# A change to a kernel

A Trainium2 kernel in raw Bass. Each change is traced through the code before it is run; then its result is given, and at the end why.

## The inputs

From the reference program:

~~~python
D_MODEL = 1024
BATCH = 1
SEQ = 256
DEPTH = 1
D_MIX = D_MODEL
ATTN_WIDTH = D_MIX // 2
CONV_WIDTH = D_MIX - ATTN_WIDTH
N_HEADS = 8
HEAD_DIM = ATTN_WIDTH // N_HEADS
CONV_KERNEL = 31
MOBA_BLOCK = 256
MOBA_TOPK = 3
Q_CHUNK = 64
ROPE_THETA = 10000.0
D_FF = -(-8 * D_MODEL // (3 * 256)) * 256
EPS = 1e-6
D_IN = 3 * ATTN_WIDTH + 2 * CONV_WIDTH
DEPTH_2 = 2
CHUNK = 64
HEAD_DIM_2 = 64
D_FF_2 = 2816
Q_BLOCK = 128
DSA_Q_BLOCK = 32
A_HEADS = D_MODEL // (4 * HEAD_DIM_2)
A_VDIM = 2 * HEAD_DIM_2
B_HEADS = D_MODEL // (2 * HEAD_DIM_2)
IDX_HEADS = 8
IDX_DIM = 32
TOPK_MAX = 256
C_HEADS = D_MODEL // HEAD_DIM_2
C_LEFT_CHUNKS = 8
MAX_REL = 256
REL_TABLE = MAX_REL + CHUNK
MIX_WIDTH = A_HEADS * A_VDIM + B_HEADS * HEAD_DIM_2
EVEN_SIZES = (2 * A_HEADS * HEAD_DIM_2, 2 * A_HEADS * HEAD_DIM_2, A_HEADS * A_VDIM,
              B_HEADS * HEAD_DIM_2, B_HEADS * HEAD_DIM_2, B_HEADS * HEAD_DIM_2,
              IDX_HEADS * IDX_DIM, IDX_DIM, IDX_HEADS)
def setup_inputs(seed=0):
    out = dict(first_inputs(seed))
    for name, value in second_inputs(seed + 1).items():
        if name != "x":
            out[name + "_2"] = value
    return out
def setup_inputs(seed=0):
    import zlib
    import numpy as np
    out = dict(_drawn_inputs(seed))
    spreads = {}
    factors = {'q_norm_g': 7.378,
     'k_norm_g': 6.8,
     'even_subln_2': 64.0,
     'odd_rel_bias_2': 4.661,
     'glu_b': 2.872,
     'conv_ln_g': 3.061,
     'norm2_g': 3.788,
     'norm_g_2': 3.266}
    for name, (base, spread) in spreads.items():
        noise = np.random.default_rng([zlib.crc32(name.encode()), seed]).standard_normal(out[name].shape)
        drawn = base * np.exp(spread * noise) if base else spread * noise
        out[name] = __import__('jax').numpy.asarray(drawn.astype(out[name].dtype))
    for name, factor in factors.items():
        out[name] = (out[name] * factor).astype(out[name].dtype)
    return out
~~~

## The kernel

This version passes the check below. Parts that the changes do not touch are left out, as marked.

~~~python
import math
from contextlib import ExitStack
import numpy as np
import concourse.bass as bass
from concourse import mybir
F32 = mybir.dt.float32
F32R = mybir.dt.float32r
ALU = mybir.AluOpType
ACT = mybir.ActivationFunctionType
AX = mybir.AxisListType
P = 128
S = 256
T = S // P
D = 1024
KT = D // P
FF = 2816
UC = 256
UNIT = KT * UC
# ... lines 19 to 21 left out
RAWS = 3
SLOTS = 6
# ... lines 24 to 47 left out
def build(nc, a, out, phases):
    stack = ExitStack()
    with stack:
        def sb(name, shape, dt=F32):
            return stack.enter_context(nc.sbuf_tensor(name, shape, dt))
        def sem(name):
            return stack.enter_context(nc.semaphore(name))
        raw = sb("raw", [P, RAWS, UNIT])
        w_hi = sb("w_hi", [P, SLOTS, UNIT], F32R)
        w_lo = sb("w_lo", [P, SLOTS, UNIT], F32R)
        x_sb = sb("x_sb", [P, T, D])
        t_both = sb("t_both", [P, KT, 2, S], F32R)
        t_hi, t_lo = t_both[:, :, 0, :], t_both[:, :, 1, :]
# ... lines 61 to 65 left out
        st = sb("st", [P, 160])
        ident = sb("ident", [P, P])
# ... lines 68 to 75 left out
        psum = stack.enter_context(nc.psum_tensor("psum", [P, 8, 512], F32))
        bank = [psum[:, i, :] for i in range(8)]
        def wv(at, *shape):
            n = int(np.prod(shape))
            v = ws[:, at:at + n]
            if len(shape) == 1:
                return v
            names = "abcd"[:len(shape)]
# ... lines 84 to 89 stand in the diff
        f_b = wv(2048, 2, 2, S)
        yg = wv(7168, T, D)
        p_rows, w_rows = wv(9216, P)[0:a["param_rows"].shape[0], :], wv(9344, P)[0:4 * TAPS, :]
        lam_in, qk_g = wv(9472, 256), wv(9728, 2, 64)
        g_line, ones = wv(7168, D)[0:1, :], wv(8192, P)[0:1, :]
        qsq = wv(2304, 512)
        s_buf, p_buf, pt_buf = wv(0, 2, 384), wv(768, 2, 384), wv(1536, 2, 384)
# ... lines 97 to 100 left out
        def attention_plan(heads, q, k, v, o, mask, h0, bias=False):
            return dict(heads=heads, q=q, k=k, v=v, o=o, mask=mask, h0=h0, bias=bias, scale=1.0 if bias else 0.125,
                        nmax=st[:, 80:80 + 2 * heads], sum=st[:, 112:112 + 2 * heads])
# ... lines 104 to 110 left out
        for ph in phases:
# ... lines 112 to 136 left out
            elif ph["which"] == "even":
# ... lines 138 to 157 left out
                def turned(c0, qk, i):
                    tile_rows = lambda t: qk[:, :, 2 * i:2 * i + 2, t * P:(t + 1) * P].rearrange("p u c s -> p c u s")
                    return [(w, c0 + HW * t + UC * i, UC, ("rope", 64, tile_rows(t), t)) for t in range(T)]
# ... lines 161 to 167 left out
            else:
# ... lines 169 to 183 left out
                ph["pairs"] = [0, 2]
                ph["units"] = ([(w, 2 * D + UC * i, UC, ("v", v[:, i % 2, HW * (i // 2):HW * (i // 2 + 1)].rearrange("p (a s) -> p a s", a=2)))
                                for i in range(4)]
                               + [(w, D * kind + UC * i, UC, ("c",)) for i in range(4) for kind in range(2)])
                ph["w_out"] = a["odd_w_out_2"][0]
            ph["views"] = V
        raw_in = [sem(f"raw_in{i}") for i in range(RAWS)]
# ... lines 191 to 200 stand in the diff
        summed0 = sem("summed0")
        yg_done = sem("yg_done")
        glu_ok = sem("glu_ok")
        tap_made = sem("tap_made")
        tap_added = sem("tap_added")
        spread_ok = sem("spread_ok")
        p_mixed = sem("p_mixed")
# ... lines 208 to 213 left out
        hi_done = sem("hi_done")
        lo_done = sem("lo_done")
        unit_used = sem("unit_used")
        pair_half = sem("pair_half")
        consts_set = sem("consts_set")
# ... lines 219 to 223 left out
        rstd_ready = sem("rstd_ready")
        xn_ready = sem("xn_ready")
        x_T = sem("x_T")
        t_hi_ok = sem("t_hi_ok")
        t_lo_ok = sem("t_lo_ok")
# ... lines 229 to 283 left out
        for ph in phases:
# ... lines 285 to 289 left out
            elif ph["kind"] == "mix":
                ph["r0"] = n_rope
                ph["half_at"] = {j: n_pairs + i + 1 for i, j in enumerate(ph.get("pairs", []))}
# ... lines 293 to 298 left out
                        continue
                    b = ph["bank"][j]
                    uses[b] += 1
                    ph["left"].append(uses[b])
                n_units += len(ph["units"]) + 4
            ph["after"] = n_units
            ph["lo0"] = n_lo
# ... lines 306 to 312 stand in the diff
        N_UNITS = n_units
        for ph, following in zip(phases, phases[1:]):
            ph["xb"] = (0, 2) if following["kind"] == "ffn" else (6, 4)
            if ph["kind"] == "edge":
                following["edge"] = ph
                ph["lend"] = following.get("which") == "even"
            else:
                ph["next"], following["early"] = following, ph["kind"] == "ffn"
# ... lines 321 to 327 left out
        def raw_view(n, w, by_rows=False):
            v = raw[:, n % RAWS, 0:KT * w]
            return v.rearrange("p (r n) -> p r n", r=2) if by_rows else v.rearrange("p (k n) -> p k n", k=KT)
        def halves_of(b):
            v = psum[:, b:b + 2, :]
            return v[:, :, 0:S], v[:, :, S:2 * S]
        def item_done(ph, j):
            return (pair_half, ph["half_at"][j]) if j in ph["half_at"] else (unit_used, ph["n0"] + j + 1)
# ... lines 336 to 341 stand in the diff
        ACT_CT, ACT_PE, DVE_PE = 1, 3, 2
        SINGLES = 11
        PE_TAPS = {ACT_PE: range(20, TAPS), DVE_PE: range(27, TAPS)}
        PIECES = [(ct, tap, min(tap + 4, TAPS)) for ct in (ACT_PE, DVE_PE) for tap in range(PE_TAPS[ct].start, TAPS, 4)]
        DVE_TAPS = [(tap, 0) for tap in range(11)]
        for n in (3, 2, 5, 3, 2, 2, 9, 5, 3, 5, 8):
            for i in range(n):
# ... lines 349 to 352 left out
        def _(sp):
            def load(n, src, width=UC, by_rows=False, turn=0):
                if n >= RAWS:
                    sp.wait_ge(lo_done, n - RAWS + 1 + SLOTS * turn)
                sp.dma_start(raw_view(n, width, by_rows), src).then_inc(raw_in[n % RAWS], 16)
            for t in range(T):
                sp.dma_start(x_sb[:, t, :], a["x"][0, t * P:(t + 1) * P, :]).then_inc(x_in[t], 16)
            for ph in phases:
                n = ph["n0"]
                if ph["kind"] == "mix":
                    for w, c0, width, _ in ph["units"]:
                        if n == 0:
                            src = col_src(w, c0)
                            sp.dma_start(raw_view(0, UC)[:, 0:KT // 2, :], src[:, 0:KT // 2, :]).then_inc(half_in, 16)
                            sp.dma_start(raw_view(0, UC)[:, KT // 2:KT, :], src[:, KT // 2:KT, :]).then_inc(raw_in[0], 16)
# ... lines 368 to 386 left out
        def _(act):
            seen = {}
            def nx(s, k=1):
                seen[id(s)] = seen.get(id(s), 0) + k
                return seen[id(s)]
            cur = [0]
            def split_hi(n, width=UC, turn=0):
# ... lines 394 to 397 left out
                nc.scalar.activation(w_hi[:, n % SLOTS, 0:w], raw[:, n % RAWS, 0:w], ACT.Copy).then_inc(hi_done, 1)
# ... lines 399 to 402 left out
            def first_half():
                act.wait_ge(half_in, 16)
                nc.scalar.activation(w_hi[:, 0, 0:UNIT // 2], raw[:, 0, 0:UNIT // 2], ACT.Copy).then_inc(half_hi, 1)
            def second_half():
                act.wait_ge(raw_in[0], 16)
                nc.scalar.activation(w_hi[:, 0, UNIT // 2:UNIT], raw[:, 0, UNIT // 2:UNIT], ACT.Copy).then_inc(hi_done, 1)
                cur[0] = 1
            def square_mean(out, x, accum):
                nc.scalar.activation(out, x, ACT.Square, scale=D ** -0.5, accum_out=accum).then_inc(sq_done, 1)
                nx(sq_done)
            def edge_stats(ph, t, between=None):
# ... lines 414 to 435 left out
                if ending:
                    act.dma_start(out[0, P:2 * P, 0:512], x_sb[:, 1, 0:512]).then_inc(out_done, 16)
                    act.wait_ge(x_ready, nx(x_ready))
                    act.dma_start(out[0, P:2 * P, 512:1024], x_sb[:, 1, 512:1024]).then_inc(out_done, 16)
                    return
                if ph["g"] is None:
                    act.wait_ge(x_ready, nx(x_ready))
                    act.dma_start(out[0, 0:P, :], x_sb[:, 0, :]).then_inc(out_done, 16)
                    return
                if ph["take"] == "post":
                    act.wait_ge(sq_done, seen[id(sq_done)])
                for h in range(1 if ph["take"] == "input" else 2):
                    if h:
                        act.wait_ge(x_ready, nx(x_ready))
                    hv, i = slice(h * 512, (h + 1) * 512), 12 + 2 * t + h
                    square_mean(junk[:, t, hv], x_sb[:, t, hv], st[:, i:i + 1])
            def edge_turned(ph, t):
                if ph["g"] is None:
                    return
                for half in range(2):
# ... lines 456 to 475 stand in the diff
                    nc.scalar.activation(p_col, bank[2][:, 0:p_col.shape[1]], ACT.Copy).then_inc(params_ok, 1)
                    nc.scalar.activation(tap_col, bank[3][:, 0:4 * TAPS], ACT.Copy).then_inc(params_ok, 1)
                    act.wait_ge(params_ok, 2)
                    return
                if not ph["early"]:
                    edge_stats(ph, 0)
                    split_to(ph["after"] + 2)
                edge_turned(ph, 0)
                if ph["take"] == "post" and not ph["early"]:
# ... lines 485 to 492 left out
            def ffn(ph):
                n0, c0 = ph["n0"], PARTS * ph["f"]
                def chunk(c, turn=0):
                    s, k = n0 + 3 * c - 1, WIDE * ph["f"] + c - 1
                    act.wait_ge(unit_used, s + 1 + turn * SLOTS)
                    nc.scalar.activation(f_b[:, 0, :, :], halves_of(4)[1], ACT.Copy).then_inc(gate_part, 1)
# ... lines 499 to 503 left out
                    nc.scalar.activation(f_b[:, 1, :, :], halves_of(6)[1], ACT.Copy).then_inc(up_part, 1)
# ... lines 505 to 507 left out
                    nc.scalar.activation(f_hi[:, c % 2, :], f_p[:, c % 2, :], ACT.Copy).then_inc(prodhi_done, 1)
# ... lines 509 to 512 left out
                def first_hi(c):
                    act.wait_ge(f_T, 4 * ph["f"] + 1 + c)
                    nc.scalar.activation(f_hi[:, c, :], bank[4 + 2 * c][:, :], ACT.Copy).then_inc(prodhi_done, 1)
                def last_silu(t):
# ... lines 517 to 520 left out
                    ts = slice(t * UC, (t + 1) * UC)
                    nc.scalar.activation(f_s[:, 0, ts], bank[4 + t][:, 0:UC], ACT.Silu).then_inc(silu_done, 1)
# ... lines 523 to 547 left out
            def keep_rope(role, b):
# ... lines 549 to 551 left out
                src = bank[b][:, 0:n]
                if role[3] is not None and role[1] == 64 and len(role[2].shape) == 4:
                    src = src.rearrange("p (c u s) -> p c u s", c=2, u=2)
                elif role[0] != "tail":
                    src = src.rearrange("p (a s) -> p a s", a=2)
                nc.scalar.activation(role[2], src, ACT.Copy).then_inc(rope_kept, 1)
# ... lines 558 to 562 left out
            def keep_pt(L, h):
# ... lines 564 to 566 left out
                nc.scalar.activation(pt_buf[:, h % 2, :], bank[5][:, 0:384], ACT.Copy).then_inc(pt_kept, 1)
            def keep_mixed(L, pair):
# ... lines 569 to 571 left out
                nc.scalar.activation(pt_buf[:, pair % 2, :], bank[5][:, 0:384], ACT.Copy).then_inc(pt_kept, 2)
            def keep_sums(b, inv):
                act.wait_ge(sums_T, nx(sums_T))
                nc.scalar.activation(inv, bank[b][:, :], ACT.Copy).then_inc(sums_kept, 1)
# ... lines 576 to 583 left out
            def mix_first(ph):
# ... lines 585 to 595 left out
                def taps(n):
                    for tap in range(made[0], made[0] + n):
                        for i, ct in enumerate((ACT_CT, ACT_PE)):
# ... lines 599 to 601 left out
                            src, w = V["hpad"][:, ct, at:at + S], tap_col[:, 4 * at + ct:4 * at + ct + 1]
# ... lines 603 to 647 left out
                nc.scalar.activation(st[:, 22:24], st[:, 20:22], ACT.Exp).then_inc(lam_exp, 1)
# ... lines 649 to 686 left out
                for g in range(2):
# ... lines 688 to 692 left out
                    nc.scalar.activation(t_hi[:, 4 + 2 * g:6 + 2 * g, :], V["z"][:, 2 * g:2 * g + 2, :], ACT.Copy).then_inc(t_hi_ok, 1)
                split_to(ph["after"] + 1)
            def mix_even(ph):
# ... lines 696 to 705 left out
                def squares(g):
                    act.wait_ge(o_done, L["h0"] + 4 * g + 4)
                    for t in range(T):
                        for q in range(2):
                            i = 32 + 4 * g + 2 * t + q
                            nc.scalar.activation(V["oa1"][g][:, t, q * P:(q + 1) * P], L["o"](4 * g + 2 * q, t), ACT.Square, scale=P ** -0.5,
                                                 accum_out=st[:, i:i + 1]).then_inc(qsq_ok, 1)
# ... lines 713 to 778 left out
            def group_hi(g, b, L=None, scaled=False):
# ... lines 780 to 785 left out
                if g < 2:
                    nc.scalar.activation(f_hi[:, g, :], bank[b][:, :], ACT.Copy).then_inc(t_hi_ok, 1)
                else:
                    nc.scalar.activation(t_hi[:, 2 * g:2 * g + 2, :], bank[b].rearrange("p (a s) -> p a s", a=2), ACT.Copy).then_inc(t_hi_ok, 1)
            def mix_odd(ph):
# ... lines 791 to 799 left out
                def part(i):
                    n, b, g, kind, c = half_of(ph, i)
                    if c:
                        act.wait_ge(unit_used, n + 1)
                    else:
                        act.wait_ge(first_half_done, 2 * g + kind + 1)
                    if i >= 2:
                        act.wait_ge(qk_kept, i - 1)
                    nc.scalar.activation(V["part"][:, i % 2, :], bank[b][:, S:2 * S], ACT.Copy, scale=1.0 if kind else 0.125).then_inc(qk_part, 1)
# ... lines 809 to 833 left out
            act.dma_start(g_line, phases[0]["g"].unsqueeze(0)).then_inc(line_in, 16)
            act.dma_start(ident[:, :], a["ident_tab"]).then_inc(ident_in, 16)
# ... lines 836 to 845 left out
        def _(pool):
            seen = {}
            def nx(s, k=1):
                seen[id(s)] = seen.get(id(s), 0) + k
                return seen[id(s)]
            nc.gpsimd.memset(minus_half[:, :], -0.5).then_inc(consts_set, 1)
            nc.gpsimd.memset(mean_w[:, :], 1.0 / HW).then_inc(consts_set, 1)
            pool.wait_ge(consts_set, 2)
            def inv_root(v):
                pool.wait_ge(ms_ready, nx(ms_ready))
                nc.gpsimd.tensor_tensor(v, v, minus_half[:, 0:1].broadcast_to([P, v.shape[1]]), ALU.pow).then_inc(rstd_ready, 1)
# ... lines 857 to 864 left out
            pool.dma_start(subln[:, :], a["even_subln_2"][0, :].partition_broadcast(P)).then_inc(setup_in[2], 16)
            posts = [ph for ph in phases if ph.get("take") == "post"]
            n_post = 0
            pres = [ph for ph in phases[1:] if ph.get("g") is not None]
            n_pre = 0
            def next_rows(post):
                if post and n_post < len(posts):
# ... lines 872 to 878 stand in the diff
                v = L["sum"][:, 2 * h:2 * h + 2]
                for t, (lo, hi) in enumerate(((0, 128), (128, 384))):
                    ins = nc.gpsimd.tensor_scalar(p_buf[:, h % 2, lo:hi], p_buf[:, h % 2, lo:hi], v[:, t:t + 1], None, ALU.mult)
                ins.then_inc(p_pooled, 1)
            for ph in phases:
                if ph.get("take") == "input":
                    pass
                elif ph["kind"] == "edge":
                    for t in range(T):
                        if ph["take"] == "post":
                            inv_root(st[:, 8 + t:9 + t])
                        if ph["g"] is not None:
                            inv_root(st[:, 2 + t:3 + t])
# ... lines 892 to 895 left out
                elif ph["kind"] == "mix" and ph["which"] == "first":
# ... lines 897 to 911 left out
                    def build(n):
                        cols = tap_col.rearrange("p (k c) -> p k c", c=4)
                        for p in range(built[0], built[0] + n):
# ... lines 915 to 918 left out
                            nc.gpsimd.tensor_tensor(V["diag"][:, 4 * (p % 2):4 * (p % 2) + hi - lo, :],
                                                    ident[:, :].unsqueeze(1).broadcast_to(shape),
                                                    cols[:, lo:hi, ct:ct + 1].broadcast_to(shape), ALU.mult).then_inc(diag_made, 1)
# ... lines 922 to 924 left out
                    pool.wait_ge(ident_in, 16)
# ... lines 926 to 967 left out
        def _(pe):
            seen = {}
            def nx(s, k=1):
                seen[id(s)] = seen.get(id(s), 0) + k
                return seen[id(s)]
# ... lines 973 to 976 left out
            def w_cols(n, width=UC):
                v = [w[:, n % SLOTS, 0:KT * width].rearrange("p (k n) -> p k n", k=KT) for w in (w_hi, w_lo)]
                return v
            fresh = [0]
            def by_channels(n, b, turn=0):
                pe.wait_ge(lo_done, n + 1 + turn * SLOTS)
                wh, wl = w_cols(n)
                for c in range(2):
                    for k in range(KT):
                        mm = three(bank[b][:, c * S:(c + 1) * S], wh[:, k, c * P:(c + 1) * P], wl[:, k, c * P:(c + 1) * P],
                                   t_hi[:, k, :], t_lo[:, k, :], k == 0, k == KT - 1)
# ... lines 988 to 1008 stand in the diff
                pe.wait_ge(hi_done, n + 1)
                for c in range(2):
                    o, cs = bank[b][:, c * S:(c + 1) * S], slice(c * P, (c + 1) * P)
                    for k in range(KT):
                        nc.tensor.matmul(o, wh[:, k, cs], t_hi[:, k, :], start=k == 0, stop=False)
                        nc.tensor.matmul(o, wh[:, k, cs], t_lo[:, k, :], start=False, stop=False)
                    if c == 0:
                        pe.wait_ge(lo_done, n + 1)
                    for k in range(KT):
# ... lines 1018 to 1024 stand in the diff
                    tile_ready(0, k)
                    nc.tensor.matmul(out, t_hi[:, k, ts], wh(k), start=k == 0, stop=False)
                    nc.tensor.matmul(out, t_lo[:, k, ts], wh(k), start=False, stop=False)
                return lambda ks=range(KT): [nc.tensor.matmul(out, t_hi[:, k, ts], wl(k), start=False, stop=k == KT - 1) for k in ks]
            def first_tile_pair(n, b):
                pe.wait_ge(hi_done, n + 2)
                finish = low_weights_last(bank[b][:, :], slice(0, P), lambda k: pair_cols(w_hi, n, k), lambda k: pair_cols(w_lo, n, k))
                pe.wait_ge(lo_done, n + 2)
                finish()
            def first_tile(n, b, at):
                pe.wait_ge(hi_done, n + 1)
                wh, wl = w_cols(n)
                finish = low_weights_last(bank[b][:, at:at + UC], slice(0, P), lambda k: wh[:, k, :], lambda k: wl[:, k, :])
                pe.wait_ge(lo_done, n + 1)
                finish()
            def by_tokens_tile(n, b, t, width=UC, at=None):
                pe.wait_ge(lo_done, n + 1)
                wh, wl = w_cols(n, width)
                ts = slice(t * P, (t + 1) * P)
# ... lines 1044 to 1048 left out
            def by_channels_wide(n, b, turn=0, low_first=False):
                pe.wait_ge(lo_done, n + 1 + turn * SLOTS)
                wh, wl = w_cols(n)
                def high():
                    for c in range(2):
                        for k in range(KT):
                            mm = nc.tensor.matmul(bank[b + c][:, :], wh[:, k, c * P:(c + 1) * P], t_both[:, k, :, :].rearrange("p a s -> p (a s)"),
                                                  start=k == 0 and not low_first, stop=k == KT - 1 and low_first, skip_group_check=low_first)
                    return mm
                def low():
                    for c in range(2):
                        for k in range(KT):
                            mm = nc.tensor.matmul(bank[b + c][:, 0:S], wl[:, k, c * P:(c + 1) * P], t_hi[:, k, :],
                                                  start=k == 0 and low_first, stop=k == KT - 1 and not low_first, skip_group_check=low_first)
                    return mm
# ... lines 1064 to 1066 left out
            def by_channels_half(n, b, c, between=None):
                wh, wl = w_cols(n)
# ... lines 1069 to 1082 left out
            def by_tokens_pair(n, b, t, between=None, width=UC, ks=range(KT)):
                pe.wait_ge(lo_done, n + 2)
                ts = slice(t * P, (t + 1) * P)
# ... lines 1086 to 1092 left out
            def first_pair_turning(n, b, turns, ahead):
                pe.wait_ge(hi_done, n + 2)
                finish = low_weights_last(bank[b][:, :], slice(0, P), lambda k: pair_cols(w_hi, n, k), lambda k: pair_cols(w_lo, n, k))
                pe.wait_ge(lo_done, n + 2)
# ... lines 1097 to 1099 left out
            def by_halves(n, lh, ll, t):
                pe.wait_ge(lo_done, n + 1)
                wh, wl = [w[:, n % SLOTS, :].rearrange("p (r n) -> p r n", r=2) for w in (w_hi, w_lo)]
# ... lines 1103 to 1107 left out
            def by_rows(n, lh, ll, first=False, last=False, turn=0, tiles=range(T), rs=range(2), hs=range(2)):
                pe.wait_ge(lo_done, n + 1 + turn * SLOTS)
                wh, wl = [w[:, n % SLOTS, :].rearrange("p (r n) -> p r n", r=2) for w in (w_hi, w_lo)]
                for r in rs:
                    for t in tiles:
                        for h in hs:
                            mm = three(bank[2 * t + h][:, :], lh(r, t), ll(r, t), wh[:, r, h * 512:(h + 1) * 512],
                                       wl[:, r, h * 512:(h + 1) * 512], first and r == 0, last and r == 1)
                if 1 not in rs:
                    pass
                elif T - 1 in tiles:
                    mm.then_inc(unit_used, 1)
                elif last:
                    mm.then_inc(summed0, 1)
            def edge(ph):
# ... lines 1123 to 1142 stand in the diff
                pe.wait_ge(setup_in[0], 16 * 2)
                for b, v in enumerate((p_rows, w_rows)):
                    n = v.shape[0]
                    nc.tensor.transpose(bank[2 + b][:, 0:n], v, ident[0:n, 0:n]).then_inc(params_T, 1)
            def keep_running(b, n):
                for _ in range(n):
                    nc.tensor.matmul(bank[b][:, 0:P], mean_w[:, :], mean_w[:, :], start=True, stop=True)
            def turn_x(ph, t):
                if ph["g"] is None:
                    return
                for k in range(KT):
                    if k % 4 == 0:
                        pe.wait_ge(xn_ready, nx(xn_ready))
                    mm = nc.tensor.transpose(bank[ph["xb"][t] + k // 4][:, (k % 4) * P:(k % 4 + 1) * P],
                                             xn[:, t, k * P:(k + 1) * P], ident[:, :])
                    if k % 4 == 3:
                        mm.then_inc(x_T, 1)
            def ffn(ph):
                n0, c0 = ph["n0"], PARTS * ph["f"]
                def down(n, c, part, turn=0, halves=False, **how):
                    pe.wait_ge(prodlo_done, c0 + part + 1 + turn * 2)
# ... lines 1164 to 1168 left out
                def turn_f(part, b):
                    pe.wait_ge(prod_done, 1 + c0 + part + 1)
# ... lines 1171 to 1224 left out
            def first_four(ph, b0, b1, width=UC, then=None, ahead=2):
# ... lines 1226 to 1232 left out
                first_pair_turning(n0 + 2, b1[0], lambda: turn_x(ph["edge"], 1), ahead).then_inc(pair_half, 1)
# ... lines 1234 to 1305 left out
            def group_rows(ph, lo0, u, t, rs=range(2), hs=range(2)):
                pe.wait_ge(t_lo_ok, lo0 + u + 1)
                if u < 2:
                    part = lambda f: lambda r, t: f[:, u, r * S + t * P:r * S + (t + 1) * P]
                    hi, lo = part(f_hi), part(f_lo)
                else:
                    part = lambda f: lambda r, t: f[:, 2 * u + r, t * P:(t + 1) * P]
                    hi, lo = part(t_hi), part(t_lo)
                by_rows(ph["n0"] + len(ph["units"]) + u, hi, lo, first=u == 0, last=u == 3, tiles=(t,), rs=rs, hs=hs)
            def mix_even(ph):
# ... lines 1316 to 1329 left out
                def turned(u):
                    r = seen.get(id(roped), 0) - r0
                    if r >= 2:
                        pe.wait_ge(rope_kept, r0 + r - (r < 5))
                    turn_rope(V, units[u][3], rope_bank(r))
# ... lines 1335 to 1363 left out
                def values(h):
                    if h % 4 == 0:
                        u = (10, 13)[h // 4 - 2]
                        pe.wait_ge(bank_free[ph["bank"][u]], left[u])
                        pe.wait_ge(t_lo_ok, lo0 + h // 4 - 1)
# ... lines 1369 to 1427 left out
            def mix_odd(ph):
# ... lines 1429 to 1432 left out
                def half(i, between=None):
                    n, b, g, kind, c = half_of(ph, i)
                    pe.wait_ge(lo_done, n + 1)
# ... lines 1436 to 1445 left out
                def values(h):
                    if h >= 8 and h % 4 == 0:
                        pe.wait_ge(t_lo_ok, lo0 + h // 4 - 1)
# ... lines 1449 to 1486 left out
            def mix_first(ph):
# ... lines 1488 to 1505 left out
                def turned(u):
                    r = seen.get(id(roped), 0)
                    if r >= 1:
                        pe.wait_ge(rope_kept, r)
                    turn_rope(V, units[u][3], 7)
# ... lines 1511 to 1587 left out
                pe.wait_ge(rstd_ready, ph["rstd"])
# ... lines 1589 to 1609 left out
        def _(dve):
            seen = {}
            def nx(s, k=1):
                seen[id(s)] = seen.get(id(s), 0) + k
                return seen[id(s)]
# ... lines 1615 to 1622 left out
            def split_lo(n, width=UC, turn=0):
                dve.wait_ge(hi_done, n + 1 + turn * SLOTS)
                w = KT * width
                nc.vector.tensor_tensor(w_lo[:, n % SLOTS, 0:w], raw[:, n % RAWS, 0:w], w_hi[:, n % SLOTS, 0:w].bitcast(F32),
                                        ALU.subtract).then_inc(lo_done, 1)
# ... lines 1628 to 1631 left out
            def split_pieces(n, pieces):
                for i in pieces:
                    dve.wait_ge(hi_done, n + 1)
                    at = slice(i * UNIT // 4, (i + 1) * UNIT // 4)
                    ins = nc.vector.tensor_tensor(w_lo[:, n % SLOTS, at], raw[:, n % RAWS, at], w_hi[:, n % SLOTS, at].bitcast(F32), ALU.subtract)
                if i == 3:
                    ins.then_inc(lo_done, 1)
                    cur[0] = n + 1
            def edge_x(ph, t, between=None, late=None, early=None):
                take = ph["take"]
# ... lines 1642 to 1650 left out
                def post_gain(h):
                    hv = slice(h * 512, (h + 1) * 512)
                    nc.vector.scalar_tensor_tensor(out=yg[:, t, hv], in0=bank[2 * t + h], scalar=ph["scale"],
                                                   in1=g_row[:, hv], op0=ALU.mult, op1=ALU.mult).then_inc(yg_done, 1)
                if take == "add":
                    for h in range(2):
                        hv = slice(h * 512, (h + 1) * 512)
                        nc.vector.tensor_tensor(x_sb[:, t, hv], bank[2 * t + h], x_sb[:, t, hv], ALU.add).then_inc(x_ready, 1)
                    nx(x_ready, 2)
                elif take == "post":
# ... lines 1661 to 1671 left out
                    dve.wait_ge(rstd_ready, nx(rstd_ready))
                    dve.wait_ge(yg_done, nx(yg_done, 2))
                    for h in range(2):
                        hv = slice(h * 512, (h + 1) * 512)
                        nc.vector.scalar_tensor_tensor(out=x_sb[:, t, hv], in0=yg[:, t, hv], scalar=st[:, 8 + t:9 + t],
                                                       in1=x_sb[:, t, hv], op0=ALU.mult, op1=ALU.add).then_inc(x_ready, 1)
# ... lines 1678 to 1691 left out
                dve.wait_ge(rstd_ready, nx(rstd_ready))
                for h in range(2):
                    hv = slice(h * 512, (h + 1) * 512)
                    nc.vector.scalar_tensor_tensor(out=xn[:, t, hv], in0=g_pre[:, hv], scalar=st[:, 2 + t:3 + t],
                                                   in1=x_sb[:, t, hv], op0=ALU.mult, op1=ALU.mult).then_inc(xn_ready, 1)
            def edge_turned(ph, t):
                if ph["g"] is None:
                    return
                for half in range(2):
                    dve.wait_ge(t_hi_ok, nx(t_hi_ok))
                    ks, ts = slice(4 * half, 4 * half + 4), slice(t * P, (t + 1) * P)
                    nc.vector.tensor_tensor(t_lo[:, ks, ts], bank[ph["xb"][t] + half].rearrange("p (k s) -> p k s", k=4),
                                            t_hi[:, ks, ts].bitcast(F32), ALU.subtract).then_inc(t_lo_ok, 1)
            def input_edge(ph):
                def mean_square(t):
                    dve.wait_ge(x_in[t], 16)
                    hv, i = slice(512, 1024), 13 + 2 * t
                    link(nc.vector.tensor_tensor_reduce(out=junk[:, t, hv], in0=x_sb[:, t, hv], in1=x_sb[:, t, hv], scale=1.0 / D, scalar=0.0,
                                                        op0=ALU.mult, op1=ALU.add, accum_out=st[:, i:i + 1]))
# ... lines 1711 to 1755 stand in the diff
                    edge_x(ph, 0)
                edge_turned(ph, 0)
                if ph["take"] == "add" and not ph["early"]:
                    split_to(ph["after"] + 2)
                    edge_x(ph, 1, lambda: split_to(ph["after"] + 3))
                    split_to(ph["after"] + 4)
                elif ph["take"] == "post" and not ph["early"]:
                    edge_x(ph, 1, lambda: split_to(cur[0] + 1))
                    split_to(ph["after"] + 4)
                elif ph["take"] == "post" and ph["g"] is not None:
# ... lines 1766 to 1773 left out
            def ffn(ph):
                n0, c0 = ph["n0"], PARTS * ph["f"]
                def chunk(c, turn=0):
# ... lines 1777 to 1786 left out
                    nc.vector.tensor_tensor(halves(f_p[:, b, :]), f_b[:, 1, :, :], halves(f_s[:, b, :]), ALU.mult).then_inc(prod_done, 1)
# ... lines 1788 to 1792 left out
                def last_prod(t):
                    dve.wait_ge(silu_done, c0 + CHUNKS + t)
                    ts = slice(t * UC, (t + 1) * UC)
                    nc.vector.tensor_tensor(f_p[:, 0, ts], bank[4 + t][:, UC:2 * UC], f_s[:, 0, ts], ALU.mult).then_inc(prod_done, 1)
                def last_lo(t):
                    dve.wait_ge(prodhi_done, c0 + CHUNKS + t)
                    nc.vector.tensor_tensor(tile_of(f_lo[:, 0, :], t), bank[4 + t][:, 0:S].rearrange("p (c s) -> p c s", c=2),
                                            tile_of(f_hi[:, 0, :], t).bitcast(F32), ALU.subtract).then_inc(prodlo_done, 1)
# ... lines 1801 to 1805 left out
                def first_lo(c):
                    dve.wait_ge(prodhi_done, c0 + 1 + c)
                    nc.vector.tensor_tensor(f_lo[:, c, :], bank[4 + 2 * c][:, :], f_hi[:, c, :].bitcast(F32), ALU.subtract).then_inc(prodlo_done, 1)
# ... lines 1809 to 1863 left out
            def maxima(L, h):
# ... lines 1865 to 1870 left out
                for t, (lo, hi) in enumerate(((0, 128), (128, 384))):
                    c = 2 * h + t
                    ins = nc.vector.tensor_tensor_reduce(
                        out=s_buf[:, h % 2, lo:hi], in0=s[:, lo:hi], in1=L["mask"](h, t),
                        scale=L["row_scale"](h, t) if "row_scale" in L else -L["scale"],
# ... lines 1876 to 1888 left out
            def mix_first(ph):
# ... lines 1890 to 1895 left out
                def taps(n):
                    for tap, ct in DVE_TAPS[at[0]:at[0] + n]:
                        src, w = V["hpad"][:, ct, tap:tap + S], tap_col[:, 4 * tap + ct:4 * tap + ct + 1]
# ... lines 1899 to 1922 left out
                def mean_square(r):
# ... lines 1924 to 1928 left out
                    nc.vector.tensor_scalar(s8, s8, 1.0 / 64, EPS, ALU.mult, ALU.add).then_inc(ms_ready, 1)
# ... lines 1930 to 1934 left out
                def rope_end(j):
# ... lines 1936 to 1941 left out
                    dve.wait_ge(rstd_ready, roots + r + 1)
                    per = st[:, root_at(r):root_at(r) + 8].rearrange("p (t h) -> p t h", t=T).unsqueeze(3).broadcast_to([P, T, 4, 64])
                    nc.vector.tensor_tensor(dst, c_, per, ALU.mult).then_inc(roped, 1)
                def rooted_maxima(h):
                    dve.wait_ge(rstd_ready, roots + 2 * (h // 4) + 2)
# ... lines 1947 to 2009 left out
                nc.vector.tensor_scalar(st[:, 10:12], bank[4][:, S:S + T], EPS, None, ALU.add).then_inc(ms_ready, 1)
# ... lines 2011 to 2013 left out
                for g in range(2):
                    nc.vector.tensor_tensor(V["z"][:, 2 * g:2 * g + 2, :], V["acc"][:, 2 * g:2 * g + 2, :],
                                            bank[5][:, 0:S].unsqueeze(1).broadcast_to([P, 2, S]), ALU.mult).then_inc(z_ok, 1)
                split_to(13)
                for g in range(2):
                    cs = slice(4 + 2 * g, 6 + 2 * g)
                    dve.wait_ge(t_hi_ok, nx(t_hi_ok))
                    nc.vector.tensor_tensor(t_lo[:, cs, :], V["z"][:, 2 * g:2 * g + 2, :], t_hi[:, cs, :].bitcast(F32), ALU.subtract)\
                        .then_inc(t_lo_ok, 1)
                split_to(ph["after"] + 1)
            tiles = ((0, 128), (128, 384))
            def add_index(V, h):
# ... lines 2026 to 2028 left out
                for t, (lo, hi) in enumerate(tiles):
                    prior = masks[:, 512 - hi + lo:512] if h == 0 else V["sel"][:, lo:hi]
                    nc.vector.scalar_tensor_tensor(out=V["sel"][:, lo:hi], in0=V["rel"][:, h % 4, lo:hi], scalar=V["iw"][:, t, h:h + 1],
                                                   in1=prior, op0=ALU.mult, op1=ALU.add).then_inc(idx_added, 1)
# ... lines 2033 to 2044 left out
            def group_scale(L, hi, b, inv):
                dve.wait_ge(o_done, L["h0"] + hi)
                dve.wait_ge(sums_kept, nx(sums_kept))
                nc.vector.tensor_tensor(bank[b][:, :], bank[b][:, :], inv, ALU.mult).then_inc(o_scaled, 1)
            def group_lo(g, b):
                dve.wait_ge(t_hi_ok, nx(t_hi_ok))
                if g < 2:
                    nc.vector.tensor_tensor(f_lo[:, g, :], bank[b][:, :], f_hi[:, g, :].bitcast(F32), ALU.subtract).then_inc(t_lo_ok, 1)
                else:
                    ks = slice(2 * g, 2 * g + 2)
                    nc.vector.tensor_tensor(t_lo[:, ks, :], bank[b].rearrange("p (a s) -> p a s", a=2), t_hi[:, ks, :].bitcast(F32),
                                            ALU.subtract).then_inc(t_lo_ok, 1)
            def mix_even(ph):
# ... lines 2058 to 2065 left out
                def take(n):
# ... lines 2067 to 2173 left out
            def mix_odd(ph):
                V, n0 = ph["views"], ph["n0"]
                L = V["L"]
                def whole(i):
                    n, b, g, kind, c = half_of(ph, i)
# ... lines 2179 to 2247 left out
def plan(a):
    def mlp(l, i):
        return dict(kind="ffn", wg=a["ffn_wg_2"][l, i], wu=a["ffn_wu_2"][l, i], wd=a["ffn_wd_2"][l, i])
    def edge(take, g, row=None, scale=None):
        return dict(kind="edge", take=take, g=g, row=row, scale=scale)
# ... lines 2253 to 2276 left out
~~~

## The check

Each version is built for the chip and then run in the instruction-level simulator with its race detector on. The run must end, and the outputs must be finite and agree with the reference within bounds. A version can fail by a data race, a semaphore race, a deadlock, NaN or inf, wrong values, a read of memory that it has not written, or a refusal by the build. The simulator fills memory that was never written with NaN and refuses most reads of bytes that still belong to an earlier tile. The race detector takes semaphore waits and drains, with what follows from them, as order. Queue order serves between TensorE's matmuls and transposes, except in the row-tile case below; on another engine it does not order a compute instruction's write after an earlier compute instruction's read, whatever the distance. It also counts as data races, when nothing orders them, two engines on one PSUM bank and 32-partition quadrant, reads included; two matmuls from different row tiles of one tiling mode into one bank and quadrant; and two Pool instructions in which different Q7 cores both read or both write the same 16 partitions, the cores being counted from each operand's start partition. A wait on an engine's compute instruction covers its earlier compute instructions. Most reads of SBUF or PSUM bytes last written under another tensor's name are refused, padding included.

## Change 1, to the kernel above

~~~diff
--- before.py
+++ after.py
@@ -84,6 +84,7 @@
             return v.rearrange(f"p ({' '.join(names)}) -> p {' '.join(names)}",
                                **{c: s for c, s in zip(names, shape)})
         xn = wv(0, T, D)
+        root_at_diag, gain_col = [wv(P * t, P) for t in range(T)], wv(T * P, KT)
         junk = wv(5120, 2, D)
         f_s = wv(3072, 2, 512)
         f_p = wv(4096, 2, 512)
@@ -191,10 +192,15 @@
         half_in = sem("half_in")
         half_hi = sem("half_hi")
         half_lo = sem("half_lo")
-        second_hi = sem("second_hi")
+        gains_T = sem("gains_T")
+        gains_kept = sem("gains_kept")
+        root_diag = sem("root_diag")
+        x_scaled = sem("x_scaled")
+        dve_hi = sem("dve_hi")
+        act_hi = sem("act_hi")
+        first_lo = sem("first_lo")
         line_in = sem("line_in")
         ones_set = sem("ones_set")
-        g_spread = sem("g_spread")
         setup_in = [sem(f"setup_in{i}") for i in range(3)]
         x_in = [sem(f"x_in{t}") for t in range(T)]
         ident_in = sem("ident_in")
@@ -306,7 +312,7 @@
             if ph.get("take") in ("add", "post"):
                 ph["x0"] = n_x
                 n_x += 2 * T
-            n_lo += {"edge": 2 * T * (ph.get("g") is not None), "ffn": 0, "mix": 4}[ph["kind"]]
+            n_lo += {"edge": 2 * T * (ph.get("g") is not None and ph.get("take") != "input"), "ffn": 0, "mix": 4}[ph["kind"]]
             n_rstd += {"edge": T * (ph.get("take") == "post") + T * (ph.get("g") is not None), "ffn": 0,
                        "mix": {"first": 5, "even": 2}.get(ph.get("which"), 0)}[ph["kind"]]
             ph["rstd"] = n_rstd
@@ -336,6 +342,8 @@
         def rope_bank(r):
             return 6 + r % 2 if r < 4 else 2
         index_bank = (4, 5, 2, 3)
+        def first_T(k):
+            return bank[(6, 7, 4, 5)[k // 2]][:, k % 2 * S:k % 2 * S + S]
         def half_of(ph, i):
             g, kind, c = i // 4, i % 2, i % 4 // 2
             return ph["n0"] + 4 + 2 * g + kind, i % 3, g, kind, c
@@ -456,20 +464,22 @@
                     act.wait_ge(x_T, nx(x_T))
                     src = bank[ph["xb"][t] + half].rearrange("p (k s) -> p k s", k=4)
                     nc.scalar.activation(t_hi[:, 4 * half:4 * half + 4, t * P:(t + 1) * P], src, ACT.Copy).then_inc(t_hi_ok, 1)
-            def input_turned(t, half):
-                nx(x_T)
-                act.wait_ge(x_T, 2 * half + t + 1)
-                src = bank[phases[0]["xb"][t] + half].rearrange("p (k s) -> p k s", k=4)
-                nc.scalar.activation(t_hi[:, 4 * half:4 * half + 4, t * P:(t + 1) * P], src, ACT.Copy).then_inc(t_hi_ok, 1)
+            def first_hi(k):
+                act.wait_ge(x_scaled, KT + k + 1)
+                nc.scalar.activation(t_hi[:, k, :], first_T(k), ACT.Copy, scale=gain_col[:, k:k + 1]).then_inc(act_hi, 1)
             def edge(ph):
                 if ph["take"] == "input":
+                    act.wait_ge(gains_T, 1)
+                    nc.scalar.activation(gain_col, bank[2][:, 0:KT], ACT.Copy).then_inc(gains_kept, 1)
                     edge_stats(ph, 0)
                     edge_stats(ph, 1)
-                    input_turned(0, 0)
+                    act.wait_ge(ident_in, 16)
+                    act.wait_ge(rstd_ready, 1)
+                    nc.scalar.activation(root_at_diag[0], ident[:, :], ACT.Copy, scale=st[:, 2:3]).then_inc(root_diag, 1)
                     first_half()
-                    nx(x_T)
-                    input_turned(0, 1)
-                    input_turned(1, 1)
+                    act.wait_ge(gains_kept, 1)
+                    for k in range(2, KT):
+                        first_hi(k)
                     second_half()
                     split_to(2)
                     act.wait_ge(params_T, 2)
@@ -872,7 +882,8 @@
                     pool.wait_ge(yg_done, 2 * T * n_post)
                     pool.dma_start(g_row[:, :], posts[n_post]["row"].partition_broadcast(P)).then_inc(grow_in, 16)
                 if n_pre < len(pres):
-                    pool.wait_ge(xn_ready, 2 * T * (n_pre + 1))
+                    if n_pre:
+                        pool.wait_ge(xn_ready, 2 * T * n_pre)
                     pool.dma_start(g_pre[:, :], pres[n_pre]["g"].partition_broadcast(P)).then_inc(gpre_in, 16)
             def scaled(L, h):
                 pool.wait_ge(inverse_ok, h // 2 - 3)
@@ -988,21 +999,36 @@
                 mm.then_inc(unit_used, 1)
             def by_channels_first(b):
                 wh, wl = w_cols(0)
-                def part(half, w, x, start=False, stop=False):
+                def high(k, x, start=False, stop=False):
                     for c in range(2):
-                        for k in range(4 * half, 4 * half + 4):
-                            mm = nc.tensor.matmul(bank[b][:, c * S:(c + 1) * S], w[:, k, c * P:(c + 1) * P], x[:, k, :],
-                                                  start=start and k == 0 and c == 0, stop=stop and k == KT - 1 and c == 1)
+                        mm = nc.tensor.matmul(bank[b][:, c * S:(c + 1) * S], wh[:, k, c * P:(c + 1) * P], x[:, k, :],
+                                              start=start and c == 0, stop=stop and c == 1)
                     return mm
-                for half in range(2):
-                    pe.wait_ge(hi_done if half else half_hi, 1)
-                    pe.wait_ge(t_hi_ok, 2 * half + 1)
-                    pe.wait_ge(second_hi, 1)
-                    part(half, wh, t_hi, start=half == 0)
-                    pe.wait_ge(t_lo_ok, 2 * half + 2)
-                    part(half, wh, t_lo)
-                    pe.wait_ge(lo_done if half else half_lo, 1)
-                    mm = part(half, wl, t_hi, stop=half == 1)
+                def low(half):
+                    for k in range(4 * half, 4 * half + 4):
+                        for c in range(2):
+                            nc.tensor.matmul(bank[b][:, c * S:(c + 1) * S], wl[:, k, c * P:(c + 1) * P], t_hi[:, k, :], start=False, stop=False)
+                pe.wait_ge(half_hi, 1)
+                for k in (0, 1):
+                    pe.wait_ge(dve_hi, k + 1)
+                    high(k, t_hi, start=k == 0)
+                for k in (2, 3):
+                    pe.wait_ge(act_hi, k - 1)
+                    high(k, t_hi)
+                pe.wait_ge(half_lo, 1)
+                low(0)
+                for k in range(4):
+                    pe.wait_ge(first_lo, k + 1)
+                    high(k, t_lo)
+                pe.wait_ge(hi_done, 1)
+                for k in range(4, KT):
+                    pe.wait_ge(act_hi, k - 1)
+                    high(k, t_hi)
+                pe.wait_ge(lo_done, 1)
+                low(1)
+                for k in range(4, KT):
+                    pe.wait_ge(first_lo, k + 1)
+                    mm = high(k, t_lo, stop=k == KT - 1)
                 mm.then_inc(unit_used, 1)
             def by_channels_second(n, b):
                 wh, wl = w_cols(n)
@@ -1018,7 +1044,7 @@
                         mm = nc.tensor.matmul(o, wl[:, k, cs], t_hi[:, k, :], start=False, stop=k == KT - 1)
                 mm.then_inc(unit_used, 1)
             def tile_ready(t, k):
-                if k % 4 == 0:
+                if k % 4 == 0 and fresh[0] is not None:
                     pe.wait_ge(t_lo_ok, fresh[0] + 2 * t + k // 4 + 1)
             def low_weights_last(out, ts, wh, wl):
                 for k in range(KT):
@@ -1123,20 +1149,23 @@
                 if ph["g"] is None:
                     return
                 if ph["take"] == "input":
+                    pe.wait_ge(consts_set, 2)
+                    keep_running(3, 28)
                     pe.wait_ge(ones_set, 1)
                     pe.wait_ge(line_in, 16)
-                    for h in range(2):
-                        nc.tensor.matmul(bank[h][:, :], ones, g_line[:, h * 512:(h + 1) * 512], start=True, stop=True).then_inc(g_spread, 1)
-                    pe.wait_ge(consts_set, 2)
-                    keep_running(3, 1)
-                    pe.wait_ge(ident_in, 16)
-                    for half in range(2):
-                        for t in range(T):
-                            pe.wait_ge(xn_ready, nx(xn_ready))
-                            for k in range(4 * half, 4 * half + 4):
-                                mm = nc.tensor.transpose(bank[ph["xb"][t] + half][:, k % 4 * P:(k % 4 + 1) * P],
-                                                         xn[:, t, k * P:(k + 1) * P], ident[:, :])
-                            mm.then_inc(x_T, 1)
+                    for k in range(KT):
+                        mm = nc.tensor.matmul(bank[2][:, k:k + 1], g_line[:, k * P:(k + 1) * P], ones[:, 0:1], start=True, stop=True)
+                    mm.then_inc(gains_T, 1)
+                    for t in range(T):
+                        if t:
+                            keep_running(3, 2)
+                        pe.wait_ge(root_diag, t + 1)
+                        for k in range(KT):
+                            nc.tensor.matmul(first_T(k)[:, t * P:(t + 1) * P], x_sb[:, t, k * P:(k + 1) * P], root_at_diag[t],
+                                             start=True, stop=True).then_inc(x_scaled, 1)
+                    fresh[0] = None
+                    nx(t_lo_ok, 0)
+                    return
                 fresh[0] = seen.get(id(t_lo_ok), 0)
                 nx(t_lo_ok, 2 * T)
             def turn_params():
@@ -1711,45 +1740,36 @@
                     dve.wait_ge(sq_done, nx(sq_done))
                     nc.vector.tensor_scalar(st[:, 2 + t:3 + t], st[:, 12 + 2 * t:13 + 2 * t], st[:, 13 + 2 * t:14 + 2 * t], EPS,
                                             ALU.add, ALU.add).then_inc(ms_ready, 1)
-                def normed(t, h):
-                    hv = slice(h * 512, (h + 1) * 512)
-                    nc.vector.scalar_tensor_tensor(out=xn[:, t, hv], in0=bank[h][:, :], scalar=st[:, 2 + t:3 + t],
-                                                   in1=x_sb[:, t, hv], op0=ALU.mult, op1=ALU.mult).then_inc(xn_ready, 1)
-                def turned(t, half):
-                    if (t, half) == (1, 0):
-                        dve.wait_ge(second_hi, 1)
-                    else:
-                        dve.wait_ge(t_hi_ok, (1, 2 + t)[half])
-                    ks, ts = slice(4 * half, 4 * half + 4), slice(t * P, (t + 1) * P)
-                    nc.vector.tensor_tensor(t_lo[:, ks, ts], bank[ph["xb"][t] + half].rearrange("p (k s) -> p k s", k=4),
-                                            t_hi[:, ks, ts].bitcast(F32), ALU.subtract).then_inc(t_lo_ok, 1)
+                def low(k):
+                    if k >= 2:
+                        dve.wait_ge(act_hi, k - 1)
+                    nc.vector.scalar_tensor_tensor(out=t_lo[:, k, :], in0=first_T(k), scalar=gain_col[:, k:k + 1], in1=t_hi[:, k, :].bitcast(F32),
+                                                   op0=ALU.mult, op1=ALU.subtract).then_inc(first_lo, 1)
                 mean_square(0)
                 mean_square(1)
-                dve.wait_ge(g_spread, 1)
-                dve.wait_ge(rstd_ready, nx(rstd_ready))
-                normed(0, 0)
-                dve.wait_ge(rstd_ready, nx(rstd_ready))
-                normed(1, 0)
-                dve.wait_ge(g_spread, 2)
-                normed(0, 1)
-                normed(1, 1)
-                dve.wait_ge(x_T, 2)
-                nc.vector.tensor_copy(t_hi[:, 0:4, P:2 * P], bank[ph["xb"][1]].rearrange("p (k s) -> p k s", k=4)).then_inc(second_hi, 1)
-                turned(0, 0)
-                turned(1, 0)
+                dve.wait_ge(ident_in, 16)
+                dve.wait_ge(rstd_ready, nx(rstd_ready, 2))
+                dve.wait_ge(root_diag, 1)
+                nc.vector.tensor_scalar(root_at_diag[1], ident[:, :], st[:, 3:4], None, ALU.mult).then_inc(root_diag, 1)
+                dve.wait_ge(gains_kept, 1)
+                for k in range(2):
+                    dve.wait_ge(x_scaled, KT + k + 1)
+                    nc.vector.tensor_scalar(t_hi[:, k, :], first_T(k), gain_col[:, k:k + 1], None, ALU.mult).then_inc(dve_hi, 1)
                 dve.wait_ge(half_hi, 1)
                 h = slice(0, UNIT // 2)
                 nc.vector.tensor_tensor(w_lo[:, 0, h], raw[:, 0, h], w_hi[:, 0, h].bitcast(F32), ALU.subtract).then_inc(half_lo, 1)
-                turned(0, 1)
-                turned(1, 1)
-                nx(t_hi_ok, 3)
+                dve.wait_ge(dve_hi, 2)
+                for k in range(4):
+                    low(k)
+                dve.wait_ge(half_lo, 1)
+                dve.wait_ge(hi_done, 1)
+                h = slice(UNIT // 2, UNIT)
+                nc.vector.tensor_tensor(w_lo[:, 0, h], raw[:, 0, h], w_hi[:, 0, h].bitcast(F32), ALU.subtract).then_inc(lo_done, 1)
+                for k in range(4, KT):
+                    low(k)
             def edge(ph):
                 if ph["take"] == "input":
                     input_edge(ph)
-                    dve.wait_ge(half_lo, 1)
-                    dve.wait_ge(hi_done, 1)
-                    h = slice(UNIT // 2, UNIT)
-                    nc.vector.tensor_tensor(w_lo[:, 0, h], raw[:, 0, h], w_hi[:, 0, h].bitcast(F32), ALU.subtract).then_inc(lo_done, 1)
                     cur[0] = 1
                     return
                 if not ph["early"]:
~~~

### Trace

1. The hunks, in order.
- `root_at_diag` = ws 0..127 and 128..255, `gain_col` = ws 256..263, all inside `xn`'s first bytes.
- Semaphores: `second_hi` and `g_spread` go; `gains_T`, `gains_kept`, `root_diag`, `x_scaled`, `dve_hi`, `act_hi`, `first_lo` come.
- `n_lo` no longer counts the input edge.
- `first_T(k)`: banks 6,6,7,7,4,4,5,5 for k=0..7, half `k % 2`, all 128 partitions.
- ACT: copies bank 2 to `gain_col`, builds `root_at_diag[0]`, writes `t_hi[k]` for k=2..7.
- Pool: the `xn_ready` wait becomes `2*T*n_pre`, skipped at 0.
- PE `by_channels_first`: reordered per k with new waits.
- `tile_ready` is skipped when `fresh[0]` is None.
- PE input edge: 30 warm-up matmuls into bank 3 (28 first, 2 before t=1), 8 gain matmuls into bank 2, 16 scaling matmuls into `first_T`.
- DVE `input_edge`: `root_at_diag[1]`, `t_hi[0..1]`, `low(k)`, both halves of `w_lo[:, 0]`.

2. Counts of `x_scaled`. PE increments once per matmul: t=0 gives 1..8, and t=1, k gives 8+k+1. So `KT + k + 1` is met when the t=1 matmul for k has completed: k=0 at 9, k=3 at 12, k=7 at 16. The Trainium skill, "TensorE: Matmul & The Clock Gate", states that matmuls start and end in program order, so value 9 covers k=0 and everything before it, and nothing after it.

3. DVE's first read against PE on bank 6. The loop is `dve.wait_ge(x_scaled, KT + k + 1)` followed by `tensor_scalar(t_hi[:, k, :], first_T(k), ...)`.
- At k=0 the wait is for 9 and the read is `bank[6][:, 0:256]`.
- PE's next matmul, t=1, k=1, writes `first_T(1)[:, 128:256]` = `bank[6][:, 384:512]` and raises 10.

Does anything order that write with the read? DVE's earlier waits are `x_in`, `dve_step`, `sq_done`, `ident_in`, `rstd_ready`, `root_diag` 1 and `gains_kept` 1; they reach PE at most through `gains_T`, which precedes all 16 matmuls. PE has no wait inside the k loop, so it does not wait for `dve_hi`. The columns are disjoint, but the bank and all four quadrants are shared. The Trainium skill, "PSUM — Partial Sum Buffer", says that two engines on one bank and quadrant collide even on disjoint columns, and that the guard must be by bank and quadrant rather than by address. The check counts the same thing. The pair has no ordering edge on any schedule. At k=1 the wait is for 10, after the last write to bank 6, so that read is clean.

4. ACT's reads against PE. `first_hi(k)` waits `x_scaled` ≥ `KT + k + 1`.
- k=2: waits 11 and reads bank 7 columns 0:256, while matmul 12 (k=3) writes bank 7 columns 384:512 unordered.
- k=3: waits 12; bank 7 is complete.
- k=4: waits 13 and reads bank 4, while matmul 14 writes bank 4. ACT's waits so far reach only 13.
- k=6: waits 15 and reads bank 5, while matmul 16 writes bank 5.
- k=7: waits 16, which is clean.

Each even k repeats the fault of step 3.

5. ACT against DVE on one bank. `low(k)` waits `act_hi` ≥ k−1, which is the increment of `first_hi(k)` (k=2 gives 1, k=7 gives 6). `low(2)` then reads bank 7 while `first_hi(3)` reads bank 7's other half; ACT waits only on `x_scaled` there. Reads against reads count, so this is a further bank race. It recurs for `low(4)` against `first_hi(5)` unless `hi_done` covers it. `dve.wait_ge(hi_done, 1)` precedes `low(4)`, and `second_half` issues that increment after all `first_hi` calls on ACT, so k=4..7 are ordered and only `low(2)` stays open.

6. `root_diag` has two producers. ACT raises it to 1. DVE raises it to 2 only after `dve.wait_ge(root_diag, 1)`. PE's waits for 1 and 2 therefore each have a single meaning, and 2 covers both diagonals. `x_sb[:, t]` reaches PE through `x_in[t]`, `ms_ready`, `rstd_ready` and `root_diag`; the Pool lines for the input roots are left out.

7. `gain_col`. PE writes `bank[2][:, k:k+1]` from `g_line[:, kP:(k+1)P]` (1×128) and `ones[:, 0:1]` (1×1), giving a 128×1 output for each k, after `ones_set` and `line_in`. Each has `start=True`, which clears bits and leaves data, and nothing accumulates. ACT reads columns 0:8 after `gains_T` 1; all eight are written. ACT's own use as `scale` follows `act.wait_ge(gains_kept, 1)`, and DVE waits for the same value. `turn_params` rewrites bank 2 later; if it follows the edge, `root_diag` 1 covers ACT's earlier copy, since that copy precedes the diagonal on ACT. The call site is left out.

8. Values. `matmul(out, x_sb[:, t, kP:(k+1)P], root_at_diag[t])` gives out[ch, tok] = x[tok, ch]·rstd[tok], 128×128. The gain per channel is then a per-partition scalar `gain_col[:, k]`. `low` computes psum·gain − hi with one PSUM tensor and one SBUF tensor, which is legal on VectorE. The arithmetic matches the old normed and transposed tile.

9. `by_channels_first`. `start` is set only for k=0, c=0, which clears the whole bank's bits, so c=1's first matmul overwrites. Each `t_hi[k]` is guarded by `dve_hi` k+1 or `act_hi` k−1, and each `t_lo[k]` by `first_lo` k+1. `low(0)` follows `half_lo`, and `low(1)` follows `lo_done` 1. The wait for `first_lo` 8 at the end covers every `t_lo`, which is what lets `tile_ready` drop its waits for later PE work. DVE's `low(0)` and `low(1)` read `t_hi[0..1]` after `dve_hi` 2.

10. Running counts. The old input edge raised `t_hi_ok` 3 times, `x_T` 4, `t_lo_ok` 4 and `xn_ready` 4. Now none of them is raised. `nx(t_hi_ok, 3)` goes, ACT's four `nx(x_T)` go, PE uses `nx(t_lo_ok, 0)`, `n_lo` drops by 4, and PE's `nx(xn_ready)` calls go. Pool's wait moves from 4·(n_pre+1) to 4·n_pre, which again means the previous pre-norm edge has finished reading `g_pre`; at n_pre=0 `g_pre` has no earlier reader in the printed lines. `rstd_ready` still advances by 2 on DVE. The counts agree.

11. Deadlock. The chain is `gains_T` (PE), then ACT's gain copy and statistics, `rstd_ready`, `root_diag` 1 and 2, `x_scaled`, and the hi and lo steps. PE's gain matmuls depend on `consts_set`, `ones_set` and `line_in` only; the writer of `ones` is left out. No cycle appears in the printed lines.

12. Weighing. The semaphore counts, shapes and values hold. The PSUM guard is by address where the rule is by bank and quadrant: DVE's read of bank 6 after `x_scaled` 9 is unordered with matmul 10 into bank 6, followed by the ACT reads of banks 7, 4 and 5 and by `low(2)` against `first_hi(3)`. These lack an edge on every schedule and lie in the first phase. The forecast is a data race by PSUM bank conflict, with a build refusal of the one-column matmul as a remote alternative.

Verdict before the run: it fails with a data race (chance of passing: 6 in 100).

### Result

The version failed with a data race.

~~~text
PsumBankConflict: PSUM bank conflict (core 0): DVE READ(psum) and the earlier PE WRITE(psum) both use PSUM bank 6, partitions 0-31, and nothing orders them: the earlier instruction is PE instruction #48 and engine DVE is only synchronized with PE instructions through #47.
Prior Instruction I-2380 :  PE Matmult out=[dt.float32@psum_set+3456:[[4096, 128], [1, 128]]] in=[dt.float32@ws_set+128:[[10128, 128], [1, 128]], dt.float32@x_sb_set+1152:[[2048, 128], [1, 128]]] start_tensor_calc=True stop_tensor_calc=True tile_size=(128, 128) tile_position=(0, 0)  update:S[x_scaled]++1
Current Instruction I-8419 : DVE TensorScalarPtr wait:S[x_scaled]>=9 out=[dt.float32r@t_both_set:[[4096, 128], [1, 256]]] in=[dt.float32@psum_set+3072:[[4096, 128], [1, 256]], dt.float32@ws_set+256:[[10128, 128], [1, 1]]] op0=AluOpType.mult reverse0=False op1=AluOpType.bypass reverse1=False apply_transpose=False is_tensor_scalar_addr=False is_scalar_tensor_tensor=False is_tensor_tensor_scan=False negate_second_output=False  update:S[dve_hi]++1
~~~

## Trying a fix

Steps 3 to 5 found it: #48 is x_scaled's tenth matmul, writing bank 6 from offset 3456, while `x_scaled>=9` covers only #47. Each reader must wait for its bank's second matmul; `low(2)` must also wait for `first_hi(3)`, the last ACT read of bank 7.

~~~diff
--- before.py
+++ after.py
@@ -466,5 +466,5 @@
                     nc.scalar.activation(t_hi[:, 4 * half:4 * half + 4, t * P:(t + 1) * P], src, ACT.Copy).then_inc(t_hi_ok, 1)
             def first_hi(k):
-                act.wait_ge(x_scaled, KT + k + 1)
+                act.wait_ge(x_scaled, KT + (k | 1) + 1)
                 nc.scalar.activation(t_hi[:, k, :], first_T(k), ACT.Copy, scale=gain_col[:, k:k + 1]).then_inc(act_hi, 1)
             def edge(ph):
@@ -1743,5 +1743,5 @@
                 def low(k):
                     if k >= 2:
-                        dve.wait_ge(act_hi, k - 1)
+                        dve.wait_ge(act_hi, (k | 1) - 1)
                     nc.vector.scalar_tensor_tensor(out=t_lo[:, k, :], in0=first_T(k), scalar=gain_col[:, k:k + 1], in1=t_hi[:, k, :].bitcast(F32),
                                                    op0=ALU.mult, op1=ALU.subtract).then_inc(first_lo, 1)
@@ -1754,5 +1754,5 @@
                 dve.wait_ge(gains_kept, 1)
                 for k in range(2):
-                    dve.wait_ge(x_scaled, KT + k + 1)
+                    dve.wait_ge(x_scaled, KT + (k | 1) + 1)
                     nc.vector.tensor_scalar(t_hi[:, k, :], first_T(k), gain_col[:, k:k + 1], None, ALU.mult).then_inc(dve_hi, 1)
                 dve.wait_ge(half_hi, 1)
~~~

The `x_scaled` waits become 10, 12, 14 and 16, each the last write into its bank, and the `act_hi` waits become 2, 4 and 6, each the last ACT read. PE raises `x_scaled` without waiting on either reader, and ACT never waits on `low`, so no cycle forms. No count changes. The remaining risk is a second fault in left-out lines, such as later reuse of the `xn` bytes or of banks 4 to 7. Chance of passing: 82 in 100.

The patched version passed the check.

Each bank takes four scaling matmuls, two per token tile, so the one that its readers wait for is the fourth, not the second. The pass confirms the three waits together in the simulator; no hunk was run alone, nor the patched version on a chip. The patch cures the fault and gives up reading one half of a bank while PE fills the other. "Last write" and "last ACT read" hold only within the input edge: `turn_rope(V, units[u][3], 7)` writes bank 7 later. "ACT never waits on `low`" holds there directly; later `unit_used` waits follow `first_lo`.

## Why change 1 failed

The rule stands in the check and in the Trainium skill, "PSUM — Partial Sum Buffer": two engines on one bank and quadrant must be ordered, even on disjoint columns and even when both read. Before the change `x_T` rose once per whole bank, after its fourth transpose, and DVE's `turned` waited for ACT's copy, or at `(1, 0)` for DVE's own copy through `second_hi`. By that page, accesses overlapping in time on a chip raise `PSUM_COLLISION`, status 1004, and colliding reads mostly return wrong data.

The trace in hindsight. Step 3 decided it and named the reported pair.

The message names only that pair; the further races of steps 4 and 5 were not run separately. The patched version has neither: ACT waits 12, 14 and 16 per bank, and `low(2)` waits for `act_hi` 2. For `low(4)` and later, `hi_done` already gave the order, as step 5 says, so the new `act_hi` values add none there.

The build accepted the one-column matmul, which settles the doubt in step 12. Steps 6, 7 and 11 rested on left-out lines (input roots, the `turn_params` call, the writer of `ones`); the patched version differs from the failing one in three waits, so those places hold in the simulator.

To carry over. When a change packs several matmul outputs into one PSUM bank, check that each VectorE or ScalarE access is ordered with every matmul into that bank and quadrant, not only with those of its own columns. Either side may do the waiting. Check also that VectorE's and ScalarE's accesses to that bank and quadrant are ordered with each other.
